# A change to a kernel

A Trainium2 kernel in Tile for eight cores. Each change is traced through the code before it is run; then its result is given, and at the end why.

## The inputs

From the reference program:

~~~python
D_MODEL = 1024
BATCH = 1
SEQ = 1024
DEPTH = 1
CHUNK = 64
HEAD_DIM = 64
RWKV_WIDTH = D_MODEL // 2
RWKV_HEADS = RWKV_WIDTH // HEAD_DIM
ATTN_WIDTH = D_MODEL - RWKV_WIDTH
ATTN_HEADS = ATTN_WIDTH // HEAD_DIM
KV_HEADS = 2
GQA_GROUP = ATTN_HEADS // KV_HEADS
KV_WIDTH = KV_HEADS * HEAD_DIM
WINDOW = 128
WINDOW_CHUNKS = WINDOW // CHUNK
DECAY_LORA = 64
AAA_LORA = 64
GATE_LORA = 128
D_FF = -(-8 * D_MODEL // (3 * 256)) * 256
NORM_EPS = 1e-6
GN_EPS = 64e-5
L2_EPS = 1e-12
NEG_INF = -1e30
RWKV_IN_WIDTH = 3 * RWKV_WIDTH + DECAY_LORA + AAA_LORA + GATE_LORA
IN_WIDTH = RWKV_IN_WIDTH + ATTN_WIDTH + 2 * KV_WIDTH
kernel_name = "hybrid_rwkv7_swa_sink_alibi_block"
_drawn_inputs = setup_float32
def setup_float32(seed: int = 0) -> dict:
    key = jax.random.key(0)
    ks = jax.random.split(key, 24)
    nrm = lambda k, shape, s: jax.random.normal(k, shape, jnp.float32) * s
    L = DEPTH
    return {
        "x": nrm(ks[0], (BATCH, SEQ, D_MODEL), 1.0),
        "norm_mix_g": 1.0 + nrm(ks[1], (L, D_MODEL), 0.02),
        "w_in": nrm(ks[2], (L, D_MODEL, IN_WIDTH), D_MODEL ** -0.5),
        "mu_shift": jax.random.uniform(ks[3], (L, RWKV_IN_WIDTH), jnp.float32),
        "w0": nrm(ks[4], (L, RWKV_WIDTH), 0.5),
        "w_up": nrm(ks[5], (L, DECAY_LORA, RWKV_WIDTH), DECAY_LORA ** -0.5),
        "a0": nrm(ks[6], (L, RWKV_WIDTH), 0.5),
        "a_up": nrm(ks[7], (L, AAA_LORA, RWKV_WIDTH), AAA_LORA ** -0.5),
        "g_up": nrm(ks[8], (L, GATE_LORA, RWKV_WIDTH), GATE_LORA ** -0.5),
        "k_k": 0.85 + nrm(ks[9], (L, RWKV_WIDTH), 0.05),
        "k_a": 1.0 + nrm(ks[10], (L, RWKV_WIDTH), 0.05),
        "r_k": nrm(ks[11], (L, RWKV_HEADS, HEAD_DIM), 0.1),
        "gn_g": 1.0 + nrm(ks[12], (L, RWKV_WIDTH), 0.02),
        "gn_b": nrm(ks[13], (L, RWKV_WIDTH), 0.02),
        "sinks": nrm(ks[14], (L, ATTN_HEADS), 1.0),
        "w_out": nrm(ks[15], (L, D_MODEL, D_MODEL), D_MODEL ** -0.5),
        "norm_ffn_g": 1.0 + nrm(ks[16], (L, D_MODEL), 0.02),
        "w_gate_up": nrm(ks[17], (L, D_MODEL, 2 * D_FF), D_MODEL ** -0.5),
        "w_down": nrm(ks[18], (L, D_FF, D_MODEL), D_FF ** -0.5),
        "norm_final_g": 1.0 + nrm(ks[19], (D_MODEL,), 0.02),
    }
def setup_float32(seed=0):
    import zlib
    import numpy as np
    out = dict(_drawn_inputs(seed))
    spreads = {}
    factors = {'norm_mix_g': 3.053,
     'k_k': 36.311,
     'gn_g': 21.847,
     'gn_b': 21.98,
     'sinks': 25.272,
     'norm_ffn_g': 4.128,
     'norm_final_g': 8.056}
    for name, (base, spread) in spreads.items():
        noise = np.random.default_rng([zlib.crc32(name.encode()), seed]).standard_normal(out[name].shape)
        drawn = base * np.exp(spread * noise) if base else spread * noise
        out[name] = __import__('jax').numpy.asarray(drawn.astype(out[name].dtype))
    for name, factor in factors.items():
        out[name] = (out[name] * factor).astype(out[name].dtype)
    return out
def setup_inputs():
    return {k: jnp.asarray(v).astype(jnp.bfloat16) for k, v in setup_float32(0).items()}
~~~

## The kernel

This version passes the check below. Parts that the changes do not touch are left out, as marked.

~~~python
import contextlib
import numpy as np
import ml_dtypes
import concourse.bass as bass
import concourse.tile as tile
from concourse import mybir
from concourse.libnrt import (
    TRN2_NUM_CORES_PER_NODE,
    PhysicalAddress,
    get_dma_mask_from_physical,
    logical_to_physical_core_id,
)
BF = mybir.dt.bfloat16
F32 = mybir.dt.float32
ACT = mybir.ActivationFunctionType
OP = mybir.AluOpType
I32 = mybir.dt.int32
AX = mybir.AxisListType
GROUPS = [list(range(8))]
NH = 8
DC = float(np.exp(-0.5) / 2.0)
MAGIC = float(0x5F3759DF)
def input_shard_spec():
    return {}
def _const_tables():
    bf = ml_dtypes.bfloat16
    i = np.arange(128)
    ident = np.eye(128)
    s, t = i[:, None], i[None, :]
    m = np.arange(64)
    nlow64 = -((i % 64)[:, None] > m[None, :]).astype(np.float32)
    nup64 = -((i % 64)[:, None] < m[None, :]).astype(np.float32)
    nust = -(s < t).astype(np.float32)
    uin = (s <= t).astype(np.float32)
    b2c = ((i // 64)[:, None] == np.arange(2)[None, :]).astype(np.float32)
    same = ((s // 64) == (t // 64)).astype(np.float32)
    cen = ident - same / 64.0
    idb = ident[:, 0:64] + ident[:, 64:128]
    con = np.concatenate([ident, nlow64, nup64, nust, uin, np.roll(ident, 64, axis=1), cen, idb, b2c], axis=1).astype(bf)
    q = (i % 64)[:, None] + 64
    dist = np.abs(q - i[None, :]).astype(np.float32)
    per = np.full((8, 64, 1), 0.375, np.float32)
    per[0] = 0.0
    bias = np.repeat(dist[None], 8, axis=0)
    bias[0, :64, :64] = 1e32
    sel = (np.arange(8)[:, None] == (np.arange(512) // 64)[None, :]).astype(np.float32)
    return con, per, sel.astype(bf), bias.astype(bf)
def _chip_of(arm):
    me = arm.logical % 8
    phys = [logical_to_physical_core_id(arm.logical - me + r, arm.node_id_4, trn_type="TRN2") for r in range(8)]
    cores = [PhysicalAddress.from_phys(p) for p in phys]
    masks = [get_dma_mask_from_physical(phys[me], p) for p in phys]
    landing = [bin(get_dma_mask_from_physical(p, phys[me])).count("1") for p in phys]
    return me, cores, masks, landing
def _engine_pairs(masks):
    free, out = list(range(16)), [0] * 8
    for r in sorted(range(8), key=lambda r: bin(masks[r]).count("1")):
        mine = [e for e in free if masks[r] >> e & 1][:2]
        free = [e for e in free if e not in mine]
        out[r] = sum(1 << e for e in mine)
    return out
def kernel(tc: tile.TileContext, ins: dict, outs: list) -> None:
# ... lines 63 to 69 left out
    x_d = ins["x"][0]
    win_d = ins["w_in"][0].rearrange("(k p) n -> p k n", p=128)
    wout_d = ins["w_out"][0]
    wgu_d = ins["w_gate_up"][0].rearrange("(k p) n -> p k n", p=128)
    wdn_d = ins["w_down"][0].rearrange("(f p) n -> p f n", p=128)
    out_d = outs[0][0]
    es = contextlib.ExitStack()
    es.enter_context(nc.allow_low_precision(reason="bf16 operands"))
    pw = es.enter_context(tc.tile_pool(name="pw", bufs=1))
    pt = es.enter_context(tc.tile_pool(name="pt", bufs=1))
    ps = es.enter_context(tc.tile_pool(name="ps", bufs=8, space=bass.MemoryType.PSUM))
    def sb(shape, dt=BF, name=None, pool=None, **kw):
        return (pool or pt).tile(shape, dt, name=name, **kw)
    def bank(shape, name, dt=F32, **kw):
        return ps.tile(shape, dt, name=name, tag="bank", **kw)
    mm = nc.tensor.matmul
    con = sb([128, 834], name="con")
    per = sb([64, 1], F32, name="per")
    xo = sb([128, 1024], name="xo")
    nc.sync.dma_start(out=xo[:], in_=x_d[bass.ds(pid_sp * 128, 128), :])
    es1 = contextlib.ExitStack()
    p1 = es1.enter_context(tc.tile_pool(name="p1", bufs=1))
    xh = sb([64, 1024], name="xh", pool=p1, tag="sC")
    nc.sync.dma_start(out=xh[:], in_=x_d[bass.ds((pid_sp * 128 + 960) % 1024, 64), :])
    nc.scalar.dma_start(out=con[:], in_=con_d[:, :])
    nc.sync.dma_start(out=per[:], in_=per_d[bass.ds(pid_sp, 1), :, :].rearrange("a p n -> (a p) n"))
    wa0 = sb([65, 512], name="wa0")
    nc.scalar.dma_start(out=wa0[0:1, :], in_=ins["w0"][0:1, :])
    nc.scalar.dma_start(out=wa0[64:65, :], in_=ins["a0"][0:1, :])
    zero = sb([128, 1], F32, name="zero")
    nc.gpsimd.memset(zero[:], 0.0)
    exp_warm = sb([128, 1], F32, name="exp_warm")
    nc.scalar.activation(exp_warm[:], zero[:], ACT.Exp)
    ss0 = sb([128, 2], F32, name="ss0")
    ss1 = sb([128, 2], F32, name="ss1")
    nc.gpsimd.memset(ss0[64:128, 1:2], 1.0)
    nc.gpsimd.memset(ss1[64:128, 1:2], 1.0)
    wrm = sb([128, 512], name="wrm", pool=p1, tag="u1")
    nc.vector.memset(wrm[:], 1.0)
    lnh = sb([128, 1], F32, name="lnh")
    nc.gpsimd.memset(lnh[:], -float(np.log(2.0)))
    ones = sb([128, 128], F32, name="ones", pool=p1)
    nc.gpsimd.memset(ones[:], 1.0)
    onesb = sb([65, 128], name="onesb", pool=p1)
    onesk = sb([128, 128], name="onesk")
    nc.vector.memset(onesk[:], 1.0)
    nc.gpsimd.memset(onesb[:], 1.0)
    E1 = sb([128, 4, 129], name="E1", pool=p1)
    nc.gpsimd.memset(E1[:, :, 0:1], 1.0)
    ident = con[:, 0:128]
    nlu = con[:, 128:256].rearrange("p (a n) -> p a n", a=2)
    nust = con[:, 256:384]
    uin = con[:, 384:512]
    swap = con[:, 512:640]
    cen = con[:, 640:768]
    idb = con[:, 768:832]
    b2c = con[:, 832:834]
    vr1 = sb([22, 128], name="vr1", pool=p1)
    vr2 = sb([20, 128], name="vr2", pool=p1)
    def vload(t, r0, nm, n, eng):
        s_ = ins[nm][0]
        if nm == "r_k":
            s_ = s_.rearrange("h d -> (h d)")
        eng.dma_start(out=t[r0:r0 + n, :], in_=s_.rearrange("(r p) -> r p", p=128))
    vload(vr1, 14, "norm_mix_g", 8, nc.gpsimd)
    vload(vr1, 0, "mu_shift", 14, nc.gpsimd)
    wchunks = {}
    def load_w(nm, c0, n):
        t = sb([128, 8, n], name="wi_" + nm, pool=pw, tag="wi_" + nm)
        for a in range(0, n, 256):
            nc.sync.dma_start(out=t[:, :, a:a + 256], in_=win_d[:, :, c0 + a:c0 + a + 256])
        wchunks[nm] = t
    waup = sb([128, 512], name="waup")
    gup = sb([128, 512], name="gup")
    kkr = sb([8, 512], name="kkr", pool=p1)
    selt = sb([8, 512], name="selt", pool=p1)
    vload(vr2, 0, "k_k", 4, nc.gpsimd)
    vload(vr2, 4, "k_a", 4, nc.gpsimd)
    vload(vr2, 8, "r_k", 4, nc.gpsimd)
    vload(vr2, 12, "norm_ffn_g", 8, nc.gpsimd)
    nc.gpsimd.dma_start(out=kkr[:], in_=ins["k_k"][0:1, :].broadcast_to([8, 512]))
    nc.gpsimd.dma_start(out=selt[:], in_=sel_d[:, :])
    load_w("l", 1536, 256)
    nc.sync.dma_start(out=waup[0:64, :], in_=ins["w_up"][0])
    nc.sync.dma_start(out=waup[64:128, :], in_=ins["a_up"][0])
    load_w("k", 512, 512)
    load_w("r", 0, 512)
    nc.sync.dma_start(out=gup[:], in_=ins["g_up"][0])
    load_w("v", 1024, 512)
    load_w("q", 1792, 512)
    load_w("kv", 2304, 256)
    dsl = sb([128, 8, 128], name="dsl", pool=p1)
    dist = sb([128, 128], name="dist", pool=p1)
    nc.sync.dma_start(out=dist[:], in_=bias_d[bass.ds(pid_sp, 1), :, :].rearrange("a p n -> (a p) n"))
    snk = sb([128, 8], name="snk")
    nc.sync.dma_start(out=snk[:], in_=ins["sinks"][0:1, :].broadcast_to([128, 8]))
    gng = sb([128, 512], name="gng")
    nc.sync.dma_start(out=gng[:], in_=ins["gn_g"][0:1, :].broadcast_to([128, 512]))
    gnb = sb([128, 512], name="gnb")
    nc.sync.dma_start(out=gnb[:], in_=ins["gn_b"][0:1, :].broadcast_to([128, 512]))
    fold = sb([128, 128], name="fold")
    foldf = sb([128, 128], F32, name="foldf")
    fold4 = sb([128, 32], name="fold4")
    foldf4 = sb([128, 4, 32], F32, name="foldf4")
    eps4 = sb([128, 1], name="eps4")
    hi = float(np.float32(1e-6 / 0.375 ** 2).astype(ml_dtypes.bfloat16))
    nc.vector.memset(eps4[0:64], hi / 64)
    nc.vector.memset(eps4[64:128], float(np.float32(1e-6 / 0.375 ** 2 - hi).astype(ml_dtypes.bfloat16)) / 64)
    wouts = []
    for a in range(2):
        w_ = sb([128, 8, 512], name=f"wout{a}", pool=pw, tag=f"wout{a}")
        nc.sync.dma_start(out=w_[:], in_=wout_d.rearrange("(k p) n -> p k n", p=128)[:, :, a * 512:a * 512 + 512])
        wouts.append(w_)
    NG = 11
    wgu = []
    def gu_src(i, a):
        return wgu_d[:, :, a * 2816 + i * 256:a * 2816 + (i + 1) * 256]
    def load_gu(i):
        if i < 6:
            g_ = sb([128, 8, 2, 256], name=f"wgu{i}", pool=pw, tag=f"wgu{i}")
        else:
            g_ = sb([128, 8, 2, 256], name=f"wgu{i}", pool=pw, tag="wi_" + "krvq"[i - 6])
        wgu.append([g_[:, :, 0, :], g_[:, :, 1, :]])
        return [(g_[:, :, a, :], gu_src(i, a)) for a in range(2)]
    for i in range(2):
        for d, s_ in load_gu(i):
            nc.sync.dma_start(out=d, in_=s_)
    some = load_gu(2)
    wdnb = sb([128, 2, 8, 512], name="wdnb")
    wdn = [[None] * 22 for _ in range(2)]
    RP = [slice(0, 64), slice(64, 128)]
    RQ = [slice(32 * i, 32 * i + 32) for i in range(4)]
    PIECES = [(RQ[2 + b], [(RQ[j], j) for j in range(4)]) for b in range(2)]
    PIECES += [(RP[0], [(RP[c], 2 * c + q) for c in range(2)]) for q in range(2)]
    late = []
    def load_some(after):
        some.extend(load_gu(3))
        for i, (d, s_) in enumerate(some):
            if i == 3:
                nc.sync.dma_start(out=d[:, 0:7, :], in_=s_[:, 0:7, :])
                late.append((d[:, 7:8, :], s_[:, 7:8, :]))
                break
            if i == 0:
                nc.vector.tensor_copy(d[0:64, 0, 0:1], after)
            nc.sync.dma_start(out=d, in_=s_)
    def load_rest(after):
        for i in range(4, 10):
            late.extend(load_gu(i))
        late.insert(1, late.pop(0))
        for i, (d, s_) in enumerate(late):
            if i == 0:
                nc.vector.tensor_copy(d[0:64, 0, 0:1], after)
            nc.sync.dma_start(out=d, in_=s_)
        gl = [sb([128, 8, 256], name=f"wgu10{a}", pool=pw, tag="wi_" + ("l", "kv")[a]) for a in range(2)]
        for a in range(2):
            nc.sync.dma_start(out=gl[a][:], in_=gu_src(10, a))
        wgu.append([gl[0][:], gl[1][:]])
        gsrc = ins["norm_final_g"].rearrange("(a n) -> a n", a=1)
        for c in range(2):
            nc.sync.dma_start(out=wa0[64 * c:64 * c + 1, :], in_=gsrc[:, c * 512:(c + 1) * 512])
    def load_dn(tiles):
        for q in range(len(tiles[0])):
            f0, n = tiles[0][q][1:]
            b = 0
            while b < n:
                m = min(2 if f0 + b >= 18 else 4, n - b)
                for a in range(2):
                    nc.sync.dma_start(out=tiles[a][q][0][:, b:b + m, :], in_=wdn_d[:, f0 + b:f0 + b + m, a * 512:a * 512 + 512])
                b += m
            for a in range(2):
                for r in range(n):
                    wdn[a][f0 + r] = tiles[a][q][0][:, r, :]
    cnt = [0]
    def rsq(v, n, pool=None, dt=F32):
        pn = v.shape[0]
        cnt[0] += 1
        y, t, u = (sb([128, n], F32, name=f"{c}{cnt[0]}", pool=pool)[0:pn, :] for c in ("rqy", "rqt", "rqu"))
        o = sb([128, n], dt, name=f"rqo{cnt[0]}", pool=pool)[0:pn, :]
        nc.vector.tensor_scalar(y.bitcast(I32), v.bitcast(I32), -0.5, MAGIC, OP.mult, OP.add)
        if n == 1:
            nc.vector.scalar_tensor_tensor(t, y, v, y, OP.mult, OP.mult)
        else:
            nc.vector.tensor_tensor(u, v, y, OP.mult)
            nc.vector.tensor_tensor(t, u, y, OP.mult)
        nc.vector.scalar_tensor_tensor(u, t, -10.0 / 3, t, OP.add, OP.mult)
        nc.vector.scalar_tensor_tensor(o, u, 5.0, y, OP.add, OP.mult)
        return o
    def warm(n, src_=None, cols=512):
        src_ = con if src_ is None else src_
        pwm = bank([128, 512], "pwm")
        for i in range(n):
            mm(pwm[:, 0:cols], lhsT=src_[:, 0:128], rhs=src_[:, 0:cols], start=True, stop=True)
    ET = mybir.EngineType
    mano = contextlib.ExitStack()
    mano.enter_context(tc.manual_schedule(engines={ET.PE, ET.Activation, ET.DVE, ET.Pool, ET.SP}))
    V_ = nc.vector
    P_ = nc.gpsimd
    every = sb([64, 8, 128], name="every", pool=p1)
    P0 = sb([64, 8, 64], name="P0")
    Sall = sb([64, 8, 64], name="Sall", pool=p1)
    nc.gpsimd.memset(Sall[:, 0, :], 0.0)
    ccs = contextlib.ExitStack()
    cc = ccs.enter_context(tc.collective(replica_groups=GROUPS, shared_outs=[every[:], P0[:]], sems=2))
    warm(11, wrm)
    junk = sb([128, 1024], name="junk", pool=p1, tag="sA")
    junk2 = sb([64, 1024], name="junk2", pool=p1, tag="sB")
    flag = sb([64, 1], F32, name="flag")
    nc.gpsimd.tensor_copy(flag[:], per[0:64, :])
    nc.scalar.activation(junk[:, 0:512], xo[:, 0:512], ACT.Square, scale=1.0 / 32, accum_out=ss0[:, 0:1])
    V_.scalar_tensor_tensor(junk[:, 512:1024], xo[:, 512:1024], 1.0 / 1024, xo[:, 512:1024], OP.mult, OP.mult, accum_out=ss1[:, 0:1])
    nc.scalar.activation(junk2[:, 0:512], xh[:, 0:512], ACT.Square, scale=1.0 / 32, accum_out=ss0[0:64, 1:2])
    V_.scalar_tensor_tensor(junk2[:, 512:1024], xh[:, 512:1024], 1.0 / 1024, xh[:, 512:1024], OP.mult, OP.mult, accum_out=ss1[0:64, 1:2])
    ssx = sb([128, 2], F32, name="ssx")
    V_.scalar_tensor_tensor(ssx[:], ss0[:], 1e-6, ss1[:], OP.add, OP.add)
    rsx = rsq(ssx[:], 2)
    dg = sb([128, 128], name="dg", pool=p1)
    dgh = sb([64, 64], name="dgh", pool=p1)
# ... lines 287 to 294 left out
    for j in range(4):
        J = slice(j * 128, (j + 1) * 128)
        mm(pwz[:, j, :], lhsT=wa0[0:1, J], rhs=onesb[0:1, :], start=(j == 0), stop=False, skip_group_check=True)
    for j in range(4):
        J = slice(j * 128, (j + 1) * 128)
# ... lines 300 to 302 left out
    def vcol(nm, j):
        o = voff[nm] + j
        return vec[:, o:o + 1]
    omu = sb([128, 14], F32, name="omu")
    nc.gpsimd.tensor_scalar(omu[:], vec[:, 0:14], -1.0, 1.0, OP.mult, OP.add)
    hT = sb([128, 8, 192], name="hT", pool=p1)
    gmix = vec[:, 14:22]
# ... lines 310 to 313 left out
    for k in range(8):
        mm(pTh[:, k, :], lhsT=xh[:, k * 128:(k + 1) * 128], rhs=dgh[:], start=True, stop=True)
    V_.tensor_tensor(hT[:, 0:4, 64:192], pTo[0][:], gmix[:, 0:4].unsqueeze(2).to_broadcast([128, 4, 128]), OP.mult)
    for k in range(4, 8):
        nc.scalar.activation(hT[:, k, 64:192], pTo[1][:, k - 4, :], ACT.Copy, scale=gmix[:, k:k + 1])
    V_.tensor_tensor(hT[:, :, 0:64], pTh[:], gmix.unsqueeze(2).to_broadcast([128, 8, 64]), OP.mult)
    pv2 = bank([128, 20], "pv2", BF)
    nc.tensor.transpose(pv2[:], vr2[:], ident[0:20, 0:20])
# ... lines 322 to 329 left out
    def by2(c):
        return c.unsqueeze(2).to_broadcast([128, 4, 2])
    b2b = b2c.unsqueeze(1).to_broadcast([128, 4, 2])
    P_.tensor_tensor(kkq[:], kcol, kcol, OP.mult)
    P_.tensor_tensor(kk2[:], b2b, by2(kkq[:]), OP.mult)
# ... lines 335 to 341 left out
    def p_mm(w, ci):
        pp = bank([128, 129], "pp")
        for k in range(8):
            mm(pp[:], lhsT=w[:, k, ci * 128:(ci + 1) * 128], rhs=hT[:, k, 63:192], start=(k == 0), stop=(k == 7))
        return pp
    def p_t1(pp, mj):
        t1 = p1.tile([128, 128], F32, name="t1", tag="t1", bufs=3)
        nc.scalar.activation(t1[:], pp[:, 1:129], ACT.Copy, scale=omu[:, mj:mj + 1])
        return t1
    def p_mix(pp, t1, mj, dst):
        V_.scalar_tensor_tensor(dst, pp[:, 0:128], vcol("mu_shift", mj), t1[:], OP.mult, OP.add)
    def proj_shift(w, ci, mj, dst):
        pp = p_mm(w, ci)
        p_mix(pp, p_t1(pp, mj), mj, dst)
# ... lines 356 to 363 left out
    for j in range(4):
        J = slice(j * 128, (j + 1) * 128)
        mm(pwz[:, j, :], lhsT=waup[0:64, J], rhs=th[:], start=False, stop=(j == 3), skip_group_check=True)
    for j in range(4):
        J = slice(j * 128, (j + 1) * 128)
# ... lines 369 to 373 left out
    G = sb([128, 4, 128], F32, name="G", pool=p1, tag="u9")
# ... lines 375 to 392 left out
    V_.tensor_scalar(ssk[:], pss[:], 0.375 ** -2, 1e-24 * 0.375 ** -2, OP.mult, OP.max)
    rnb = rsq(ssk[:], 8, pool=p1, dt=BF)
    nc.scalar.activation(E2[:], G[:], ACT.Exp, scale=DC, bias=lnh[:])
    nc.scalar.activation(E1[:, :, 1:129], G[:], ACT.Exp, scale=-DC)
# ... lines 397 to 419 left out
    X, T = [None, None], [None, None]
    N21 = sb([128, 8, 64], name="N21", pool=p1)
    P_.tensor_copy(N21[64:128, :, :], idb[64:128, :].unsqueeze(1).to_broadcast([64, 8, 64]))
    Azk = sb([128, 8, 128], name="Azk", pool=p1, tag="u7")
    Ark = sb([128, 8, 128], name="Ark")
    Arb = sb([128, 8, 128], name="Arb")
    PP = [slice(0, 64), slice(64, 128)]
    def hv(tl, p):
        return tl.rearrange("q (j p) n -> q j p n", p=2)[:, :, p, :]
    def b4(a, n=64):
        return a.unsqueeze(1).to_broadcast([128, 4, n])
    pvb = sb([128, 4, 129], name="pvb", pool=p1)
    rk = sb([128, 4, 128], name="rk", pool=p1)
    dW = sb([128, 4, 128], name="dW", pool=p1)
    V = sb([128, 512], name="V")
    khT = sb([128, 512], name="khT", pool=p1)
    bhT = sb([128, 512], name="bhT", pool=p1)
    Y = sb([128, 8, 128], name="Y", pool=p1, tag="u9")
    gsb = sb([128, 512], name="gsb")
    vps = [None, None]
    def v_mm(c):
        q, i = divmod(c, 2)
        if i == 0:
            vps[q] = bank([128, 2, 129], "pp")
        for k in range(8):
            mm(vps[q][:, i, :], lhsT=wchunks["v"][:, k, c * 128:(c + 1) * 128], rhs=hT[:, k, 63:192], start=(k == 0), stop=(k == 7))
    def v_ev(q):
        nc.scalar.activation(pvb[:, 2 * q:2 * q + 2, :], vps[q][:], ACT.Copy)
    def f_V():
        pv_ = bank([128, 512], "pV")
        for j in range(4):
            J = slice(j * 128, (j + 1) * 128)
            mm(pv_[:, J], lhsT=pvb[:, j, 1:129], rhs=Dvc[:, 1, j, :], start=True, stop=False)
            mm(pv_[:, J], lhsT=pvb[:, j, 0:128], rhs=Dvc[:, 0, j, :], start=False, stop=True)
        nc.scalar.activation(V[:], pv_[:], ACT.Copy)
    def f_tok(src_, dst, eng):
        ptk = bank([128, 512], "ptk")
        for j in range(4):
            mm(ptk[:, j * 128:(j + 1) * 128], lhsT=src_[:, j, :], rhs=dW[:, j, :], start=True, stop=True)
        if eng == "a":
            nc.scalar.activation(dst[:], ptk[:], ACT.Copy)
        else:
            V_.tensor_copy(dst[:], ptk[:])
    def f_yz():
        ptk = bank([128, 512], "ptk")
        for j in range(4):
            mm(ptk[:, j * 128:(j + 1) * 128], lhsT=zr[:, j, 0, :], rhs=ident, start=True, stop=True)
        nc.scalar.activation(Y[:, :, 0:64], ptk[:].rearrange("p (h n) -> p h n", h=8), ACT.Copy, scale=-1.0)
    def f_n21(p):
        pn21 = bank([64, 4, 64], "pn21")
        for j in range(4):
            mm(pn21[:, j, :], lhsT=bt[PP[p], j, 0:64], rhs=zr[PP[p], j, 0, 64:128], start=True, stop=True)
        nc.scalar.activation(hv(N21[0:64], p), pn21[:], ACT.Copy, scale=-1.0)
    def f_A(p, lhs, sl, dst, mask):
        pk = bank([128, 4, 128], "pk")
        for j in range(4):
            mm(pk[:, j, :], lhsT=lhs[PP[p], j, :], rhs=zr[PP[p], j, sl, :], start=True, stop=True)
        V_.tensor_tensor(hv(dst[:], p), pk[:], b4(mask, 128), OP.mult)
    def f_A2(lhs, sl, dst, mask):
        pk = [bank([128, 4, 128], f"pk{p}") for p in range(2)]
        for j in range(4):
            for p in range(2):
                mm(pk[p][:, j, :], lhsT=lhs[PP[p], j, :], rhs=zr[PP[p], j, sl, :], start=True, stop=True)
        for p in range(2):
            V_.tensor_tensor(hv(dst[:], p), pk[p][:], b4(mask, 128), OP.mult)
    def f_yv():
        pyv = bank([128, 8, 64], "pyv")
        for h in range(8):
            mm(pyv[:, h, :], lhsT=Azk[:, h, :], rhs=V[:, h * 64:(h + 1) * 64], start=True, stop=True)
        nc.scalar.activation(Y[:, :, 64:128], pyv[:], ACT.Copy)
    rp.append(p_mm(wchunks["r"], 2))
    rp.append(p_mm(wchunks["r"], 3))
    for j in range(4):
        nc.scalar.activation(dW[:, j, :], ident, ACT.Copy, scale=wc[:, j:j + 1])
    rt.append(p_t1(rp[2], 2))
    v_mm(0)
    for p in range(2):
        P = PP[p]
        pn = bank([128, 2, 4, 64], "pn")
        for j in range(4):
            for b in range(2):
                mm(pn[PP[b], 0, j, :], lhsT=zr[P, j, 0, PP[b]], rhs=bt[P, j, PP[b]], start=True, stop=True)
                mm(pn[PP[b], 1, j, :], lhsT=bt[P, j, PP[b]], rhs=zr[P, j, 0, PP[b]], start=True, stop=True)
        X[p] = (pn, p1.tile([128, 2, 4, 64], BF, name=f"X{p}", tag=f"X{p}", bufs=2))
    for j in range(2):
        p_mix(rp[j], rt[j], j, rs[:, j, :])
    for p in range(2):
        pn, xt = X[p]
        V_.tensor_tensor(xt[:], pn[:], nlu.unsqueeze(2).to_broadcast([128, 2, 4, 64]), OP.mult)
        X[p] = xt
        T[p] = p1.tile([128, 4, 64], BF, name=f"T{p}", tag=f"T{p}", bufs=2)
        P_.tensor_tensor(T[p][:], xt[:, 1], b4(idb), OP.add)
    rt.append(p_t1(rp[3], 3))
    f_yz()
    for p in range(2):
        f_n21(p)
    P_.tensor_tensor(kt[:], kp[:], E2[:], OP.mult)
    def square(p, lev, act):
        px = bank([128, 2, 4, 64], "px")
        for j in range(4):
            for b in range(2):
                mm(px[PP[b], 0, j, :], lhsT=X[p][PP[b], 1, j, :], rhs=X[p][PP[b], 0, j, :], start=True, stop=True)
                if lev < 4:
                    mm(px[PP[b], 1, j, :], lhsT=X[p][PP[b], 0, j, :], rhs=X[p][PP[b], 1, j, :], start=True, stop=True)
        nx = p1.tile([128, 2, 4, 64], BF, name=f"X{p}", tag=f"X{p}", bufs=2)
        w = 2 if lev < 4 else 1
        if act:
            nc.scalar.activation(nx[:, 0:w], px[:, 0:w], ACT.Copy)
        else:
            V_.tensor_copy(nx[:, 0:w], px[:, 0:w])
        return nx
    def accum(p, Xl):
        pa = bank([128, 4, 64], "pt")
        nt = p1.tile([128, 4, 64], BF, name=f"T{p}", tag=f"T{p}", bufs=2)
        for j in range(4):
            for b in range(2):
                mm(pa[PP[b], j, :], lhsT=Xl[PP[b], 0, j, :], rhs=T[p][PP[b], j, :], start=True, stop=True)
        V_.tensor_tensor(nt[:], pa[:], T[p][:], OP.add)
        T[p] = nt
    X1 = [None, None]
    X1[0] = square(0, 0, True)
    X1[1] = square(1, 0, False)
    v_mm(1)
    v_ev(0)
    v_mm(2)
    for j in (2, 3):
        p_mix(rp[j], rt[j], j, rs[:, j, :])
    P_.tensor_tensor(zr[:, :, 1, :], rs[:], E1[:, :, 1:129], OP.mult)
    P_.tensor_tensor(rk[:], rs[:], kp[:], OP.mult)
    tg = sb([128, 128], F32, name="tg", pool=p1)
    sg = sb([128, 128], name="sg", pool=p1)
    p_mix(lp, lt, 13, lo[:, 1, :])
    for h in range(8):
        P_.tensor_scalar(dsl[:, h, :], dist[:], -(2.0 ** -(h + 1)), None, OP.mult)
    P_.tensor_tensor(fold[:], ident, swap, OP.add)
    c375 = 0.375 ** -2
    P_.tensor_scalar(foldf[:], fold[:], c375, None, OP.mult)
    P_.tensor_tensor(fold4[:], fold[:, 0:32], fold[:, 32:64], OP.add)
    P_.tensor_scalar(foldf4[:], fold4[:].unsqueeze(1).to_broadcast([128, 4, 32]), c375, None, OP.mult)
    fills = [lambda: (v_mm(3), v_ev(1), f_V()),
             lambda: (f_A(0, kt, 0, Azk, nust), f_tok(bt, bhT, "a")),
             lambda: (f_A(1, kt, 0, Azk, nust), f_tok(kt, khT, "a")),
             lambda: (f_A(0, bt, 1, Arb, uin), f_yv()),
             lambda: None]
    for lev in range(5):
        Xl = list(X1)
        for p in range(2):
            if lev < 4:
                X[p] = Xl[p]
                X1[p] = square(p, lev + 1, p == 0 or lev in (1, 2, 3))
        for p in range(2):
            accum(p, Xl[p])
        fills[lev]()
    nc.scalar.activation(tg[:], lo[:, 1, :], ACT.Tanh, scale=0.5)
    P_.tensor_scalar(sg[:], tg[:], 0.5, 0.5, OP.mult, OP.add)
    Dvm = sb([128, 2, 4, 2], name="Dvm", pool=p1)
    b64 = sb([128, 4], F32, name="b64", pool=p1)
    P_.tensor_scalar(b64[:, 0:2], b2c, 1.0 / 64, None, OP.mult)
    P_.tensor_scalar(b64[:, 2:4], b2c, 0.5, None, OP.mult)
    P_.tensor_tensor(Dvm[:, 0], b64[:, 0:2].unsqueeze(1).to_broadcast([128, 4, 2]), by2(vec[:, 8:12]), OP.mult)
    P_.tensor_tensor(Dvm[:, 1], b64[:, 0:2].unsqueeze(1).to_broadcast([128, 4, 2]), by2(omu[:, 8:12]), OP.mult)
    rkb = sb([128, 4, 2], name="rkb")
    P_.tensor_tensor(rkb[:], b64[:, 2:4].unsqueeze(1).to_broadcast([128, 4, 2]), by2(vec[:, 30:34]), OP.mult)
    qT = sb([128, 4, 128], name="qT", pool=p1)
    kT = sb([128, 192], name="kT", pool=p1)
    kTs = sb([128, 192], name="kTs", pool=p1)
    VA = sb([128, 2, 128], name="VA", pool=p1)
    pq2 = [None, None]
    def q_mm(c):
        q, i = divmod(c, 2)
        if i == 0:
            pq2[q] = bank([128, 2, 128], "pp")
        for k in range(8):
            mm(pq2[q][:, i, :], lhsT=wchunks["q"][:, k, c * 128:(c + 1) * 128], rhs=hT[:, k, 64:192], start=(k == 0), stop=(k == 7))
    def ev(p, o, i):
        if p == 0:
            nc.scalar.activation(o, i, ACT.Copy)
        else:
            V_.tensor_copy(o, i)
    def a_stage(p, nm, R, lhs, K):
        t = [bank([128, 2, 128], f"{nm}{h}") for h in range(2)]
        for j in range(4):
            mm(t[j // 2][R, j % 2, :], lhsT=lhs(j), rhs=hv(Y[:], p)[K, j, :], start=True, stop=True)
        for h in range(2):
            ev(h, hv(Y[:], p)[R, 2 * h:2 * h + 2], t[h][R])
    TOP, BOT = slice(0, 64), slice(64, 128)
    def a_top(p):
        a_stage(p, "pa", TOP, lambda j: T[p][TOP, j, :], TOP)
    def a_mid(p):
        a_stage(p, "pb", BOT, lambda j: N21[:, 2 * j + p, :], slice(0, 128))
    def a_bot(p):
        a_stage(p, "pc", BOT, lambda j: T[p][BOT, j, :], BOT)
    mb = sb([64, 8, 128], name="mb")
    QT = sb([64, 8, 128], name="QT")
    def warm_q(n):
        for i in range(n):
            mm(pq2[0][:, 1, :], lhsT=ident, rhs=ident, start=True, stop=True)
    a_top(0)
    a_top(1)
    q_mm(0)
    a_mid(0)
    a_mid(1)
    pms = [bank([64, 4, 128], f"pm{p}") for p in range(2)]
    for p in range(2):
        for j in range(4):
            H = slice((2 * j + p) * 64, (2 * j + p) * 64 + 64)
            mm(pms[p][:, j, 0:64], lhsT=dW[:, j, PP[p]], rhs=ident[:, PP[p]], start=(j == 0), stop=False, skip_group_check=True)
            mm(pms[p][:, j, 64:128], lhsT=khT[:, H], rhs=V[:, H], start=False, stop=False, skip_group_check=True)
    warm_q(4)
    a_bot(0)
    a_bot(1)
    warm_q(4)
    Yf = Y
    for p in range(2):
        for j in range(4):
            h = 2 * j + p
            H = slice(h * 64, h * 64 + 64)
            mm(pms[p][:, j, 0:64], lhsT=Yf[:, h, 0:64], rhs=bhT[:, H], start=False, stop=True, skip_group_check=True)
            mm(pms[p][:, j, 64:128], lhsT=bhT[:, H], rhs=Yf[:, h, 64:128], start=False, stop=True, skip_group_check=True)
        ev(1 - p, hv(mb[:], p), pms[p][:])
    def swap_slots(dst, src, sem):
        for arm in tc.SwitchCoreId([ET.Pool], n=4 * TRN2_NUM_CORES_PER_NODE):
            me, cores, masks, _ = _chip_of(arm)
            pairs = _engine_pairs(masks)
            cc.remote_dma_fused([
                bass.RemoteDMATransfer(
                    srcs=[bass.Src(src[:, d, :])],
                    dsts=[bass.Dst(dst[:, me, :], rid=cores[d].rid, pnc=cores[d].pnc, write_sem=sem.sem)],
                    dma_engine_mask=pairs[d],
                )
                for d in range(8)
            ])
        return 16
    load_some(mb[:, 6, 127:128])
    inc = swap_slots(every, mb, cc.sems[0])
    f_A(1, bt, 1, Arb, uin)
    ppk = bank([128, 192], "pp")
    for k in range(8):
        mm(ppk[:], lhsT=wchunks["kv"][:, k, 0:128], rhs=hT[:, k, :], start=(k == 0), stop=(k == 7))
    nc.scalar.activation(kT[:], ppk[:], ACT.Copy)
    q_mm(1)
    nc.scalar.activation(qT[:, 0:2, :], pq2[0][:], ACT.Copy, scale=0.125)
    f_A2(kt, 1, Ark, uin)
    ppk2 = bank([128, 192], "pp")
# ... lines 664 to 668 left out
    def g_qt(p):
        pq_ = bank([64, 4, 128], "pq_")
        for j in range(4):
            h = 2 * j + p
            mm(pq_[:, j, :], lhsT=ident[:, PP[p]], rhs=zr[:, j, 1, :], start=True, stop=False)
            mm(pq_[:, j, :], lhsT=Yf[:, h, 0:64], rhs=Arb[:, h, :], start=False, stop=True)
        V_.tensor_copy(hv(QT[:], p), pq_[:])
# ... lines 676 to 681 left out
    def hd(t, p):
        return t[:].rearrange("q (j p) -> q j p", p=2)[:, :, p]
    def g_sc(p):
        mm(psc[p][:], lhsT=ident, rhs=hv(dsl[:], p), start=True, stop=False, skip_group_check=True)
        for i in range(4):
            h = 2 * i + p
            kx = kT if (h // 4) == p else kTs
            for c in range(2):
                mm(psc[p][c * 64:c * 64 + 64, i, :], lhsT=qT[PP[p], i, c * 64:c * 64 + 64], rhs=kx[PP[p], c * 64:c * 64 + 128],
                   start=False, stop=True, skip_group_check=True)
    def d_max(p, a):
        A = slice(2 * a, 2 * a + 2)
        V_.tensor_reduce(hd(mx, p)[:, A], psc[p][:, A, :], AX.X, OP.max)
    def d_exp(p):
        V_.tensor_tensor(hd(mx, p), hd(mx, p), hd(snk, p), OP.max)
        if p:
            load_rest(Sall[:, 7, 63:64])
        V_.tensor_scalar(hd(nmx, p), hd(mx, p), -1.0, None, OP.mult)
        for h in (p, 2 + p, 4 + p, 6 + p):
            nc.scalar.activation(Pe[:, h, :], psc[p][:, h // 2, :], ACT.Exp, bias=nmx[:, h:h + 1], accum_out=den[:, h:h + 1])
            if h == 2:
                nc.scalar.activation(bon[:], pbo[0][:], ACT.Copy)
    def d_es(p):
        V_.tensor_tensor(hd(es_, p), hd(snk, p), hd(mx, p), OP.subtract)
        nc.scalar.activation(hd(es_, p), hd(es_, p), ACT.Exp)
    pO = [bank([128, 4, 64], f"pO{g}") for g in range(2)]
    Pn = sb([128, 8, 128], name="Pn", pool=p1, tag="sC")
    PT = sb([128, 8, 128], name="PT", pool=p1, tag="sA")
# ... lines 710 to 714 left out
    def t_tr(p):
        pts[p] = bank([128, 4, 128], f"ppT{p}", BF)
        for j in range(4):
            nc.tensor.transpose(pts[p][:, j, :], Pn[:, 2 * j + p, :], ident)
    def t_pt(p):
        for j in ((0, 4),) if p == 0 else ((0, 2), (2, 4)):
            nc.scalar.activation(PT[:, 4 * p + j[0]:4 * p + j[1], :], pts[p][:, j[0]:j[1]], ACT.Copy)
    def t_pv(p):
        if p == 0:
            pts[2] = bank([128, 4, 128], "po")
        for g in range(2):
            for c in range(2):
                mm(pts[2][PP[p], 2 * g:2 * g + 2, c * 64:c * 64 + 64], lhsT=VA[:, c, g * 64:g * 64 + 64],
                   rhs=PT[:, 4 * p + 2 * g:4 * p + 2 * g + 2, c * 64:c * 64 + 64], start=True, stop=True)
    def t_mx():
        for j in (0, 2):
            nc.scalar.activation(mixT[:, 4 + j:6 + j, :], pts[2][:, j:j + 2], ACT.Copy)
    vap = [None]
    def g_va(a):
        if a == 0:
            vap[0] = bank([128, 2, 128], "pp")
        for k in range(8):
            mm(vap[0][:, a, :], lhsT=hT[:, k, a * 64:a * 64 + 128], rhs=wchunks["kv"][:, k, 128:256], start=(k == 0), stop=(k == 7))
    def g_gate():
        pg = bank([128, 512], "pg")
        mm(pg[:], lhsT=sg[:], rhs=gup[:], start=True, stop=True)
        return pg
    pbo = [None]
    def g_bonus():
        pbo[0] = bank([128, 2, 8], "pbo")
        for j in range(4):
            mm(pbo[0][:, 0, 2 * j:2 * j + 2], lhsT=rk[:, j, :], rhs=rkb[:, j, :], start=True, stop=True)
            mm(pbo[0][:, 1, 2 * j:2 * j + 2], lhsT=pvb[:, j, 1:129], rhs=Dvm[:, 1, j, :], start=True, stop=False)
            mm(pbo[0][:, 1, 2 * j:2 * j + 2], lhsT=pvb[:, j, 0:128], rhs=Dvm[:, 0, j, :], start=False, stop=True)
    def g_po(g):
        for h in range(4 * g, 4 * g + 4):
            H = slice(h * 64, h * 64 + 64)
            mm(pO[g][:, h % 4, :], lhsT=Ark[:, h, :], rhs=V[:, H], start=(h % 4 == 0), stop=False, skip_group_check=True)
            mm(pO[g][:, h % 4, :], lhsT=Arb[:, h, :], rhs=Yf[:, h, 64:128], start=False, stop=False, skip_group_check=True)
    def d_den(p):
        V_.tensor_tensor(hd(den, p), hd(den, p), hd(es_, p), OP.add)
    def d_pn(p, hs=(0, 2, 4, 6)):
        for h in (h + p for h in hs):
            V_.tensor_scalar(Pn[:, h, :], Pe[:, h, :], den[:, h:h + 1], None, OP.mult)
    x3 = {}
    def piece_mm(t, lhs, rhs, **kw):
        rows, parts = PIECES[t]
        for p_, cb in parts:
            mm(x3[t][p_, :], lhsT=lhs[:, rows], rhs=rhs(cb), skip_group_check=True, **kw)
    def x3_id(t):
        x3[t] = bank([128, 256], f"x3{t}")
        piece_mm(t, ident, lambda cb: xo[:, cb * 256:cb * 256 + 256], start=True, stop=False)
    def x3_mix(t, k, stop):
        piece_mm(t, mixT[:, k, :], lambda cb: wouts[cb // 2][:, k, cb % 2 * 256:cb % 2 * 256 + 256], start=False, stop=stop)
# ... lines 769 to 772 left out
    def step(c):
        mm(pS[:, c - 1, :], lhsT=every[:, c, 0:64], rhs=(Sall[:, c, :] if c > 1 else every[:, 0, 64:128]), start=False, stop=True, skip_group_check=True)
        V_.tensor_copy(Sall[:, c + 1, :], pS[:, c - 1, :])
# ... lines 776 to 795 left out
    c3 = c2[:].rearrange("p (h n) -> p h n", h=8)
    P_.tensor_tensor(c3, V[:].rearrange("p (h n) -> p h n", h=8), bon[:, 1].unsqueeze(2).to_broadcast([128, 8, 64]), OP.add)
    P_.tensor_tensor(c3, c3, bon[:, 0].unsqueeze(2).to_broadcast([128, 8, 64]), OP.mult)
    P_.tensor_tensor(Gg[:], gng[:], gsb[:], OP.mult)
    P_.tensor_tensor(c2[:], c2[:], gnb[:], OP.add)
# ... lines 801 to 805 left out
    d_den(0)
    V_.reciprocal(hd(den, 0), hd(den, 0))
    d_pn(0, (0, 2))
    d_den(1)
    d_pn(0, (4, 6))
    V_.reciprocal(hd(den, 1), hd(den, 1))
    d_pn(1)
    cc.wait_inc(cc.sems[1], inc, acquire=[P0[:]])
# ... lines 814 to 836 left out
    V_.tensor_scalar(var[:], var[:], 0.375 ** -2, 64e-5 * 0.375 ** -2, OP.mult, OP.add)
    rv = rsq(var[:], 8, dt=BF)
    x3_id(3)
    mixr = sb([128, 8, 64], name="mixr")
# ... lines 841 to 846 left out
    for g in range(2):
        V_.tensor_tensor(og[:, 4 * g:4 * g + 4], pO[g][:], rv[:, 4 * g:4 * g + 4].unsqueeze(2).to_broadcast([128, 4, 64]), OP.mult)
    for g in range(2):
        V_.tensor_tensor(mixr[:, 4 * g:4 * g + 4], og[:, 4 * g:4 * g + 4], Gg3[:, 4 * g:4 * g + 4], OP.mult)
        for j in (2 * g, 2 * g + 1):
            mm(pmx[g][:, j % 2, :], lhsT=mixf[:, j * 128:(j + 1) * 128], rhs=ident, start=False, stop=True, skip_group_check=True)
    for g in range(2):
        ev(g, mixT[:, 2 * g:2 * g + 2, :], pmx[g][:])
    for k in (6, 7):
        x3_mix(1, k, False)
    es1.close()
    p2 = es.enter_context(tc.tile_pool(name="p2", bufs=1, reuse_waits="tile"))
    load_dn([[(sb([128, 14, 512], name=f"wdn{a}a", pool=p2), 0, 14), (wdnb[:, a], 14, 8)] for a in range(2)])
    yb = sb([128, 4, 256], name="yb", pool=p2)
    gfin = sb([128, 512], name="gfin", pool=p2)
    gfin4 = sb([128, 256], name="gfin4", pool=p2)
    x3b = sb([128, 4, 256], name="x3b", pool=p2, tag="tA")
    ss2 = sb([128, 4], F32, name="ss2")
    h2T = sb([128, 8, 128], name="h2T", pool=p2)
    gf = vec[:, voff["norm_ffn_g"]:voff["norm_ffn_g"] + 8]
    gfA, gfB = gf.rearrange("p (c j) -> p j c", c=2), gf.rearrange("p (c j) -> p j c", c=4)
    h2A, h2B = h2T[:].rearrange("p (c j) r -> p j c r", c=2), h2T[:].rearrange("p (c j) r -> p j c r", c=4)
    def h2_mm(t):
        ph = bank([128, 2, 128], "ph")
        for u in range(2):
            mm(ph[:, u, :], lhsT=x3b[:, t, u * 128:(u + 1) * 128], rhs=ident, start=True, stop=True)
        if t < 2:
            V_.tensor_tensor(h2B[:, :, :, PIECES[t][0]], ph[:].rearrange("p u (c r) -> p u c r", c=4), gfB.unsqueeze(3).to_broadcast([128, 2, 4, 32]), OP.mult)
        else:
            J = slice(2 * t - 4, 2 * t - 2)
            V_.tensor_tensor(h2A[:, J, :, RP[0]], ph[:].rearrange("p u (c r) -> p u c r", c=2), gfA[:, J].unsqueeze(3).to_broadcast([128, 2, 2, 64]), OP.mult)
    def x3_sq(t):
        nc.scalar.activation(yb[:, t], x3[t][:], ACT.Square, scale=1.0 / 32, accum_out=ss2[:, t:t + 1])
    def x3_out(t):
        nc.scalar.activation(x3b[:, t], x3[t][:], ACT.Copy)
    for k in (0, 2):
        for t in range(2):
            x3_mix(t, k, False)
            x3_mix(t, k + 1, k == 2)
    x3_out(0)
    x3_out(1)
    for k in (4, 5, 6, 7, 0, 1, 2, 3):
        x3_mix(2, k, k == 3)
    h2_mm(0)
    h2_mm(1)
    x3_out(2)
    x3_sq(0)
    for k in (4, 5, 6, 7):
        x3_mix(3, k, False)
    h2_mm(2)
    for k in range(4):
        x3_mix(3, k, k == 3)
    x3_out(3)
    actT = sb([128, 22, 128], name="actT", pool=p2)
    pgus = {}
    def gu_mm(i, q, a):
        if q == 0 and a == 0:
            pgus[i] = bank([128, 4, 128], "pgu")
        for u in range(2):
            for k in (2 * q, 2 * q + 1, 2 * q + 4, 2 * q + 5):
                mm(pgus[i][:, 2 * a + u, :], lhsT=wgu[i][a][:, k, u * 128:(u + 1) * 128], rhs=h2T[:, k, :],
                   start=(q == 0 and a == 0 and u == 0 and k == 0), stop=(q == 1 and k == 7), skip_group_check=True)
    gu_mm(0, 0, 0)
    gu_mm(0, 0, 1)
    h2_mm(3)
    for i in (1, 2, 3):
        x3_sq(i)
    gu_mm(1, 0, 0)
    gu_mm(1, 0, 1)
    fss = sb([128, 4, 64], name="fss", pool=p2)
    for t in range(4):
        f_ = fold4[:] if t < 2 else fold[:, 0:64]
        V_.tensor_scalar(fss[:, t, 0:f_.shape[1]], f_, ss2[:, t:t + 1], None, OP.mult)
    v2 = sb([128, 128], F32, name="v2", pool=p2)
    mano.close()
    mano2 = contextlib.ExitStack()
    mano2.enter_context(tc.manual_schedule(engines={ET.PE}))
    for i in range(NG):
        for q in range(2):
            for a in range(2):
                if q == 1 or i > 1:
                    gu_mm(i, q, a)
        if i == 0:
            pR = bank([128, 128], "pR")
            for t in range(4):
                mm(pR[:, PIECES[t][0]], lhsT=onesk[:], rhs=fss[:, t, 0:(32 if t < 2 else 64)], start=(t == 0), stop=(t != 2), skip_group_check=True)
            nc.vector.tensor_scalar(v2[:], pR[:], 1e-6, c375, OP.add, OP.mult)
            R2 = rsq(v2[:], 128, pool=p2)
        if i == NG - 1:
            nc.gpsimd.partition_broadcast(gfin[:], wa0[64:65, :], channels=128)
            nc.gpsimd.partition_broadcast(gfin[0:64, :], wa0[0:1, :], channels=64)
            for p_, cb in PIECES[0][1]:
                nc.gpsimd.tensor_copy(gfin4[p_, :], gfin[p_, cb % 2 * 256:cb % 2 * 256 + 256])
        pgu = pgus.pop(i)
        gu = p2.tile([128, 4, 128], F32, name="gu", tag="gu", bufs=2)
        nc.vector.tensor_tensor(gu[:], pgu[:], R2.unsqueeze(1).to_broadcast([128, 4, 128]), OP.mult)
        sg2 = p2.tile([128, 2, 128], F32, name="sg2", tag="sg2", bufs=2)
        nc.scalar.activation(sg2[:], gu[:, 0:2], ACT.Tanh, scale=0.5)
        sg3 = p2.tile([128, 2, 128], F32, name="sg3", tag="sg3", bufs=2)
        nc.vector.scalar_tensor_tensor(sg3[:], sg2[:], 1.0, gu[:, 0:2], OP.add, OP.mult)
        nc.vector.scalar_tensor_tensor(actT[:, 2 * i:2 * i + 2, :], sg3[:], 0.5, gu[:, 2:4], OP.mult, OP.mult)
    outv = out_d.rearrange("(r p) f -> p r f", r=8)
    yA, yB = [sb([128, 4, 1024], name=f"yA{i}", pool=pw, tag=f"wout{i}") for i in range(2)]
    for t in (yA, yB):
        nc.gpsimd.memset(t[:], 0.0)
    PARTS = [(RP[0], RP, [(0, 1), (2, 4), (5, 6), (3, 7)], yA[:])]
    PARTS += [(RQ[2 + b], RQ, [(0, 2, 4, 6), (1, 3, 5, 7)], yB[:, 2 * b:2 * b + 2]) for b in range(2)]
    xg = [sb([128, 256 if g else 512], name=f"xg{g}", pool=p2) for g in range(3)]
    ya = [sb([128, 256 if g else 512], name=f"ya{g}", pool=p2) for g in range(3)]
    ss3 = sb([128, 4], F32, name="ss3")
    se = sb([128, 1], F32, name="se")
    pf = {}
    ccs = contextlib.ExitStack()
    cc = ccs.enter_context(tc.collective(replica_groups=GROUPS, shared_outs=[yA[:], yB[:]], sems=8))
    def down(t, f):
        piece_mm(t, actT[:, f, :], lambda cb: wdn[cb // 2][f][:, cb % 2 * 256:cb % 2 * 256 + 256], start=False, stop=(f == 21))
    def sq_rows(t):
        nc.scalar.activation(yb[:, t], x3[t][:], ACT.Square, scale=1.0 / 32, accum_out=ss3[:, t:t + 1])
    def xg_rows(t):
        o, gn = (xg[t + 1][:], gfin4[:]) if t < 2 else (xg[0][:, t * 256 - 512:t * 256 - 256], gfin[:, t * 256 - 512:t * 256 - 256])
        nc.vector.tensor_tensor(o, x3[t][:], gn, OP.mult)
    def fold_rows(g, src_):
        if src_ is None or not g:
            pf[g] = bank([128, 1], "pfold")
        if src_ is None:
            mm(pf[g][:], lhsT=onesk[:], rhs=eps4[:], start=True, stop=False, skip_group_check=True)
        else:
            mm(pf[g][:], lhsT=foldf4[:].rearrange("p a b -> p (a b)") if g else foldf[:], rhs=src_, start=(g == 0), stop=True, skip_group_check=True)
    def norm_rows(g):
        r = rsq(pf[g][:], 1)
        a = 0 if g else 96
        if a:
            nc.scalar.activation(ya[g][:, 0:a], xg[g][:, 0:a], ACT.Copy, scale=r)
        nc.vector.tensor_scalar(ya[g][:, a:], xg[g][:, a:], r, None, OP.mult)
        rows, P, sets, land = PARTS[g]
        w = 1024 // len(P)
        for j, p_ in enumerate(P if g == 2 else ()):
            o, x_ = land[P[0], 0, j * w:j * w + w], xg[g][p_, :]
            if j == 3:
                nc.vector.tensor_scalar(o, x_, r[p_, :], None, OP.mult)
            else:
                nc.scalar.activation(o, x_, ACT.Copy, scale=r[p_, :])
    def send_rows(g):
        rows, P, sets, land = PARTS[g]
        sems = cc.sems[2 * g + 2:2 * g + 4] if g else cc.sems[0:4]
        w = 1024 // len(P)
        for arm in tc.SwitchCoreId([ET.Pool, ET.SP], n=4 * TRN2_NUM_CORES_PER_NODE):
            me, cores, masks, landing = _chip_of(arm)
            i = [me in st for st in sets].index(True)
            if me % 2:
                nc.gpsimd.tensor_copy(ya[g][0:1, w - 1:w], ya[g][0:1, w - 1:w])
            for j, p_ in enumerate(P if me or g < 2 else ()):
                cc.remote_dma(land[P[sets[i].index(me)], i, j * w:j * w + w], ya[g][p_, :], remote_sem=sems[i], pid=cores[0].pnc, routing_id=cores[0].rid, dma_engine_mask=masks[0])
            if me == 0:
                for i, st in enumerate(sets):
                    cc.wait_inc(sems[i], len(P) * sum(landing[r] for r in st if r or g < 2), acquire=[land[:, i, :]])
                for i, st in enumerate(sets):
                    d = st[1] - st[0]
                    nc.sync.dma_start(out=outv[rows, st[0]:st[-1] + 1:d, :].rearrange("p r f -> r p f"), in_=land[:, i, :])
    F1 = 6
    for t in range(2):
        for f in range(F1):
            down(t, f)
    for f in range(22):
        for t in (2, 3):
            down(t, f)
    for t in range(2):
        fold_rows(t + 1, None)
    sq_rows(2)
    sq_rows(3)
    xg_rows(2)
    nc.vector.scalar_tensor_tensor(se[:], ss3[:, 2:3], 0.5e-6, ss3[:, 3:4], OP.add, OP.add)
    xg_rows(3)
    for t in range(2):
        for f in range(F1, 22):
            down(t, f)
            if t == 0 and f == F1 + 6:
                fold_rows(0, se[:])
                norm_rows(0)
                send_rows(0)
            if t == 1 and f == F1 + 6:
                fold_rows(1, ss3[:, 0:1])
                norm_rows(1)
                send_rows(1)
        sq_rows(t)
        xg_rows(t)
    fold_rows(2, ss3[:, 1:2])
    norm_rows(2)
    send_rows(2)
    ccs.close()
    mano2.close()
    es.close()
~~~

## The check

Each version is built for the chip and then run in the instruction-level simulator with its race detector on. The run must end, and the outputs must be finite and agree with the reference within bounds. A version can fail by a data race, a semaphore race, a deadlock, NaN or inf, wrong values, a read of memory that it has not written, or a refusal by the build. The simulator fills memory that was never written with NaN and refuses most reads of bytes that still belong to an earlier tile. Tile gives a tile its slot at its first write; tiles of one tag take their slots in the order in which the code first writes them, while other ready work may be reordered; a deadlock over slots is found when the kernel is built. The race detector takes semaphore waits and drains, with what follows from them, as order. Queue order serves between TensorE's matmuls and transposes, except in the row-tile case below; on another engine it does not order a compute instruction's write after an earlier compute instruction's read, whatever the distance. It also counts as data races, when nothing orders them, two engines on one PSUM bank and 32-partition quadrant, reads included; two matmuls from different row tiles of one tiling mode into one bank and quadrant; and two Pool instructions in which different Q7 cores both read or both write the same 16 partitions, the cores being counted from each operand's start partition. A wait on an engine's compute instruction covers its earlier compute instructions. Most reads of SBUF or PSUM bytes last written under another tensor's name are refused, padding included.

## Change 1, to the kernel above

~~~diff
--- before.py
+++ after.py
@@ -172,9 +172,11 @@
     fold4 = sb([128, 32], name="fold4")
     foldf4 = sb([128, 4, 32], F32, name="foldf4")
     eps4 = sb([128, 1], name="eps4")
-    hi = float(np.float32(1e-6 / 0.375 ** 2).astype(ml_dtypes.bfloat16))
+    mhalf = sb([128, 1], F32, name="mhalf")
+    nc.vector.memset(mhalf[:], -0.5)
+    hi = float(np.float32(1e-6).astype(ml_dtypes.bfloat16))
     nc.vector.memset(eps4[0:64], hi / 64)
-    nc.vector.memset(eps4[64:128], float(np.float32(1e-6 / 0.375 ** 2 - hi).astype(ml_dtypes.bfloat16)) / 64)
+    nc.vector.memset(eps4[64:128], float(np.float32(1e-6 - hi).astype(ml_dtypes.bfloat16)) / 64)
     wouts = []
     for a in range(2):
         w_ = sb([128, 8, 512], name=f"wout{a}", pool=pw, tag=f"wout{a}")
@@ -553,9 +555,9 @@
         P_.tensor_scalar(dsl[:, h, :], dist[:], -(2.0 ** -(h + 1)), None, OP.mult)
     P_.tensor_tensor(fold[:], ident, swap, OP.add)
     c375 = 0.375 ** -2
-    P_.tensor_scalar(foldf[:], fold[:], c375, None, OP.mult)
+    P_.tensor_copy(foldf[:], fold[:])
     P_.tensor_tensor(fold4[:], fold[:, 0:32], fold[:, 32:64], OP.add)
-    P_.tensor_scalar(foldf4[:], fold4[:].unsqueeze(1).to_broadcast([128, 4, 32]), c375, None, OP.mult)
+    P_.tensor_copy(foldf4[:], fold4[:].unsqueeze(1).to_broadcast([128, 4, 32]))
     fills = [lambda: (v_mm(3), v_ev(1), f_V()),
              lambda: (f_A(0, kt, 0, Azk, nust), f_tok(bt, bhT, "a")),
              lambda: (f_A(1, kt, 0, Azk, nust), f_tok(kt, khT, "a")),
@@ -973,7 +975,8 @@
         else:
             mm(pf[g][:], lhsT=foldf4[:].rearrange("p a b -> p (a b)") if g else foldf[:], rhs=src_, start=(g == 0), stop=True, skip_group_check=True)
     def norm_rows(g):
-        r = rsq(pf[g][:], 1)
+        r = sb([128, 1], F32, name=f"r3{g}")[:]
+        nc.gpsimd.tensor_tensor(r, pf[g][:], mhalf[:], OP.pow)
         a = 0 if g else 96
         if a:
             nc.scalar.activation(ya[g][:, 0:a], xg[g][:, 0:a], ACT.Copy, scale=r)
~~~

### Trace

1. The diff, hunk by hunk.
 - Hunk 1: adds `mhalf`, an SBUF tile [128, 1] F32 in pool `pt` with its own tag, and a VectorE memset of it to -0.5. `hi` becomes bf16(1e-6) without the factor 1/0.375², and the second half of `eps4` changes likewise.
 - Hunk 2: `foldf` and `foldf4` become plain GpSimd copies of `fold` and of a broadcast of `fold4`; the factor `c375` is dropped.
 - Hunk 3: in `norm_rows(g)`, `r = rsq(pf[g][:], 1)` becomes a new tile `r3{g}` [128, 1] F32 and `nc.gpsimd.tensor_tensor(r, pf[g][:], mhalf[:], OP.pow)`. The buffers are `pf[g]` (tag "bank"), `mhalf` and `r3{g}`.

2. Hunk 1, `mhalf`. Writer: `nc.vector.memset(mhalf[:], -0.5)`, all 128 partitions, 4 bytes each. It stands before `mano`, in the setup part, and the only readers are in `norm_rows`, far later. Is the write under the same name as the read? Yes, the closure refers to the same tile. `mhalf` has its own tag and `pt` lasts until `es.close()`, so its slot is not reused. Growth is one small column, plus three `r3` columns in place of the `rqy`, `rqt`, `rqu` and `rqo` tiles that three calls of `rsq` with n == 1 no longer make; the space falls or stays about level. This closes by that count.

3. Hunk 1, `eps4`. The old chain: `rsq` starts from the bit guess with MAGIC and evaluates (t·(t − 10/3) + 5)·y, where t = v·y². At the exact root t = 1 the bracket is 1 − 3.333 + 5 = 2.667, which is 1/0.375. So `rsq(v)` is about 2.667/sqrt(v), and v carrying 0.375⁻² brings the result to 1/sqrt of the unscaled value. With v = m·7.111, sqrt(v) = 2.667·sqrt(m), and 2.667/(2.667·sqrt(m)) = 1/sqrt(m). With `pow` at -0.5 the factor must be absent, and hunks 1 and 2 remove it from all terms: epsilon, `foldf` and `foldf4`.

4. The epsilon sum. `mm(pf[g][:], lhsT=onesk[:], rhs=eps4[:], start=True, ...)` sums 64·hi/64 + 64·lo/64 = hi + lo, about 1e-6. Group 0 instead has epsilon through `se`: `nc.vector.scalar_tensor_tensor(se[:], ss3[:, 2:3], 0.5e-6, ss3[:, 3:4], OP.add, OP.add)`. `foldf` adds two partitions, so 2·0.5e-6 = 1e-6; formerly that sum was multiplied by c375 in `foldf`, now by 1. The values agree in all three groups.

5. Other users of the rescaled data. Does another reader of `foldf`, `foldf4` or `eps4` still expect the factor? The printed readers are only `fold_rows`. `c375` itself stays defined and is still read in `nc.vector.tensor_scalar(v2[:], pR[:], 1e-6, c375, OP.add, OP.mult)`, where the reader `R2` still uses `rsq`. `fss` reads `fold` and `fold4`, unaltered. The printed part shows no stale scale.

6. Hunk 2, the operands. `P_.tensor_copy(foldf[:], fold[:])`: SBUF bf16 to SBUF F32, 128 by 128. The producer `P_.tensor_tensor(fold[:], ident, swap, OP.add)` is on the same engine, on the same partitions; the Trainium skill (GPSIMD Engine Reference) warns that consecutive Pool instructions are not ordered across cores, but here core k reads partitions 16k to 16k+15 that the same core wrote, and Tile inserts the semaphores for the dependence anyway. The second copy has output [128, 4, 32] and an input broadcast to [128, 4, 32] through step 0 in the middle dim. The shapes match, and both tiles are in SBUF. `tensor_scalar` had the same operands in the same places. This closes on shape and memory.

7. Hunk 3, the memory of the inputs. The line is `nc.gpsimd.tensor_tensor(r, pf[g][:], mhalf[:], OP.pow)`. Where does `pf[g]` live? `pf[g] = bank([128, 1], "pfold")`, and `def bank(...)` returns `ps.tile(shape, dt, name=name, tag="bank", **kw)`, where `ps` is `tc.tile_pool(name="ps", bufs=8, space=bass.MemoryType.PSUM)`. So the first input is a PSUM operand, [128, 1] F32, and the issuing engine is fixed as GpSimd, not chosen by `nc.any`.

8. Is a GpSimd read of PSUM possible? The Trainium skill (PSUM — Partial Sum Buffer) states that GpSimd has neither read nor write access to PSUM, and that any GpSimd operation with a PSUM operand fails the back end's verifier with "GPSIMD Instructions cannot access PSUM". Is there an intervening copy to SBUF? `fold_rows` only issues matmuls into `pf[g]`; `norm_rows(0)` follows `fold_rows(0, se[:])` directly. There is none. The old path read `pf[g][:]` inside `rsq` by `nc.vector.tensor_scalar` and `nc.vector.scalar_tensor_tensor`, on VectorE, which may read PSUM.

9. The trips. g = 0 at t == 0, f == 12: the tile `pf[0]` is made by the `not g` arm, and the instruction is traced with a PSUM first input. g = 1 at t == 1, f == 12: `pf[1]` was made earlier by `fold_rows(1, None)`, the same memory. g = 2 after the loops: the same. All three carry the fault, and none sits behind a branch on the core id, so each of the eight cores' programs holds it.

10. Remaining questions, briefly. Does the pow give NaN? `pf[g]` holds a sum of squares plus 1e-6, positive, so -0.5 gives a finite value. Is `r[p_, :]` in `norm_rows(2)` still valid? `r` is an access pattern of [128, 1], sliced by partitions as before. Later readers of `r` on ScalarE and VectorE are in SBUF and get Tile's waits. Whether GpSimd supports `OP.pow` with a tensor exponent the Trainium skill does not say; the matter is not needed.

11. Weighing. The arithmetic of the rescaling is consistent, and the new tiles are written before they are read. What is met first is the PSUM operand of a Pool instruction, on every schedule and in the build itself, before any value is computed. The forecast is a refusal by the build on the first `tensor_tensor` of `norm_rows`.

Verdict before the run: the build refuses it (chance of passing: 3 in 100).

### Result

The version was refused by the build.

~~~text
ValueError: I-3248 (InstTensorTensor): ins[0], tensor 'pfold_3245', is in PSUM, which the Pool engine (nc.gpsimd) cannot read or write, and the compiler refuses it. Issue this instruction on nc.vector or nc.scalar, or give it a tensor in SBUF
~~~

## Trying a fix

Steps 7 and 8 found this. The refused `ins[0]`, tensor `pfold_3245`, is `pf[g]` from `bank([128, 1], "pfold")`, and `InstTensorTensor` I-3248 is the Pool `pow` in `norm_rows`. A VectorE copy into SBUF supplies a legal operand and keeps the one-instruction power on GpSimd.

~~~diff
--- before.py
+++ after.py
@@ -977,5 +977,7 @@
     def norm_rows(g):
         r = sb([128, 1], F32, name=f"r3{g}")[:]
-        nc.gpsimd.tensor_tensor(r, pf[g][:], mhalf[:], OP.pow)
+        ms3 = sb([128, 1], F32, name=f"ms3{g}")
+        nc.vector.tensor_copy(ms3[:], pf[g][:])
+        nc.gpsimd.tensor_tensor(r, ms3[:], mhalf[:], OP.pow)
         a = 0 if g else 96
         if a:
~~~

Every operand of the Pool instruction is then in SBUF, and `pf[g]` is read only by VectorE, as before the change. Tile orders matmul, copy, `pow` and the readers of `r`. Three [128, 1] tiles cost less than the removed `rsq` tiles. The scale arithmetic agrees in all three groups. The remaining risk is a second refusal, of `OP.pow` in a Pool `tensor_tensor`, which the first may have hidden; it is moderate. Chance of passing: 80 in 100.

The patched version passed the check.

The run confirms that the PSUM operand was the fault, and that the check accepts `OP.pow` with a tensor exponent on GpSimd; the patched version was not run on a chip. The patch cures the fault and keeps the power on Pool and the unscaled constants. It gives up the direct read: each `norm_rows` call adds a VectorE copy and a tile. In the patched version hunks 1 and 2 were tested together with hunk 3.

## Why change 1 failed

The rule that decides the case stands in the message and in the Trainium skill's page on PSUM: GpSimd can neither read nor write PSUM. The line names its engine, so nothing moves the instruction elsewhere. Before the change, `rsq(pf[g][:], 1)` read the same bank through `nc.vector` instructions, which may read PSUM; that choice of engine protected these lines.

On a chip. The build refuses this version, so no program exists and nothing reaches a chip.

The trace in hindsight. The forecast was right, by the real cause. Steps 7 and 8 decided it. Recounted: 1/2.667 is 0.375, 0.375⁻² is 7.111, the epsilon sums give about 1e-6 in all three groups, and f == 12 follows from F1 + 6. The passing run bears out the dropped factor in `foldf` and `foldf4` of steps 3 to 5, since the patched version keeps the unscaled constants with a power of -0.5 that carries no factor of 2.667; that the epsilon terms agree rests on the recount. Step 10's doubt, whether GpSimd supports `OP.pow` with a tensor exponent, is settled for the check: the patched version runs that operation on Pool and passes. The trace named no second fault, and the run showed none.

To carry over. When a change moves an operation to `nc.gpsimd`, trace every operand to the pool that allocates it: a tile from a PSUM pool is refused there, whatever the arithmetic.
